# A change to a kernel

A Trainium2 kernel in raw Bass. Each change is traced through the code before it is run; then its result is given, and at the end why.

## The inputs

From the reference program:

~~~python
D_MODEL = 1024
BATCH = 1
SEQ = 1024
DEPTH = 1
DEC_BATCH = 8
DEC_SEQ = 8
PAST_LEN = 4096
PAGE_SIZE = 128
N_Q_HEADS = 8
N_KV_HEADS = 2
HEAD_DIM = 64
GQA_GROUP = N_Q_HEADS // N_KV_HEADS
WINDOW = 128
ATTN_BLOCK = WINDOW
ROPE_THETA = 10000.0
N_RET_HEADS = 4
RET_KEY_DIM = 128
RET_VAL_DIM = 256
RET_CHUNK = 128
RET_THETA = 10000.0
D_FF = ((8 * D_MODEL // 3 + 127) // 128) * 128
DEEPNORM_ALPHA = (2.0 * DEPTH) ** 0.25
DEEPNORM_BETA = (8.0 * DEPTH) ** -0.25
LN_EPS = 1e-5
GN_EPS = 1e-6
NEG_INF = -1e30
Q_W = N_Q_HEADS * HEAD_DIM
KV_W = N_KV_HEADS * HEAD_DIM
RQ_W = N_RET_HEADS * RET_KEY_DIM
RV_W = N_RET_HEADS * RET_VAL_DIM
IN_SPLITS = (Q_W, KV_W, KV_W, RQ_W, RQ_W, RV_W, RV_W, D_MODEL, D_MODEL)
VALUE_GROUPS = (2, 5)
N_IN = sum(IN_SPLITS)
kernel_name = 'hybrid_swa_sink_retention_macaron_deepnorm_step'
_drawn_inputs = setup_inputs
def setup_inputs(seed: int = 0) -> dict:
    key = jax.random.key(seed)
    ks = jax.random.split(key, 16)
    f32 = jnp.float32
    W = min(WINDOW, PAST_LEN)
    x_prompt = jax.random.normal(ks[0], (BATCH, SEQ, D_MODEL), f32)
    x_sample = jax.random.normal(ks[1], (DEC_BATCH, DEC_SEQ, D_MODEL), f32)
    cache_k = jax.random.normal(ks[2], (DEPTH, DEC_BATCH, W, N_KV_HEADS, HEAD_DIM), f32)
    cache_v = jax.random.normal(ks[3], (DEPTH, DEC_BATCH, W, N_KV_HEADS, HEAD_DIM), f32) * DEEPNORM_BETA
    state_ret = jax.random.normal(ks[4], (DEPTH, DEC_BATCH, N_RET_HEADS, RET_KEY_DIM, RET_VAL_DIM), f32) * 0.5
    ln_g = 1.0 + 0.02 * jax.random.normal(ks[5], (DEPTH, 3, D_MODEL), f32)
    ln_b = 0.02 * jax.random.normal(ks[6], (DEPTH, 3, D_MODEL), f32)
    ffn_wi = jax.random.normal(ks[7], (DEPTH, 2, D_MODEL, 2 * D_FF), f32) * (D_MODEL ** -0.5)
    ffn_wo = jax.random.normal(ks[8], (DEPTH, 2, D_FF, D_MODEL), f32) * (D_FF ** -0.5) * DEEPNORM_BETA
    col_scale = jnp.concatenate([jnp.full((w,), DEEPNORM_BETA if gi in VALUE_GROUPS else 1.0, f32) for gi, w in enumerate(IN_SPLITS)])
    w_in = jax.random.normal(ks[9], (DEPTH, D_MODEL, N_IN), f32) * (D_MODEL ** -0.5) * col_scale
    attn_sinks = jax.random.normal(ks[10], (DEPTH, N_Q_HEADS), f32)
    w_br_attn = jax.random.normal(ks[11], (DEPTH, Q_W, D_MODEL), f32) * (Q_W ** -0.5)
    w_br_ret = jax.random.normal(ks[12], (DEPTH, RV_W, D_MODEL), f32) * (RV_W ** -0.5)
    w_o = jax.random.normal(ks[13], (DEPTH, D_MODEL, D_MODEL), f32) * (D_MODEL ** -0.5) * DEEPNORM_BETA
    return {'x_prompt': x_prompt, 'x_sample': x_sample, 'cache_k': cache_k, 'cache_v': cache_v,
            'state_ret': state_ret, 'ln_g': ln_g, 'ln_b': ln_b, 'ffn_wi': ffn_wi, 'ffn_wo': ffn_wo,
            'w_in': w_in, 'attn_sinks': attn_sinks, 'w_br_attn': w_br_attn, 'w_br_ret': w_br_ret, 'w_o': w_o}
def setup_inputs(seed=0):
    import zlib
    import numpy as np
    out = dict(_drawn_inputs(seed))
    spreads = {}
    factors = {}
    for name, (base, spread) in spreads.items():
        noise = np.random.default_rng([zlib.crc32(name.encode()), seed]).standard_normal(out[name].shape)
        drawn = base * np.exp(spread * noise) if base else spread * noise
        out[name] = __import__('jax').numpy.asarray(drawn.astype(out[name].dtype))
    for name, factor in factors.items():
        out[name] = (out[name] * factor).astype(out[name].dtype)
    return out
~~~

## The kernel

This version passes the check below. Parts that the changes do not touch are left out, as marked.

~~~python
from contextlib import ExitStack
import numpy as np
import concourse.bass as bass
from concourse import mybir
F32 = mybir.dt.float32
FR = mybir.dt.float32r
ACT = mybir.ActivationFunctionType
ALU = mybir.AluOpType
AXX = mybir.AxisListType.X
P = 128
D = 1024
KT = D // P
DFF = 2816
NJ = DFF // P
NI = NJ // 2
SEQ, DB, DT = 1024, 8, 8
# ... lines 17 to 19 left out
SR = DB * DT
BANK = 512
HQ, HKV, HD = 8, 2, 64
# ... lines 23 to 25 left out
NG = 3
# ... lines 27 to 37 left out
for _n, _w in (("qa", 512), ("ka", 128), ("va", 128), ("qr", 512), ("kr", 512), ("vr", 1024), ("gr", 1024),
# ... lines 39 to 71 left out
def units_of(G):
    return [(t, h) for t in range(3 if G < NG - 1 else 2) for h in range(GQ // 2)]
def gates_before_attention(G):
    return 5 if G == NG - 1 else 4
def gate_bank(G, i):
    return 3 + (i + 1) % 3 if i < gates_before_attention(G) else 6 + i % 2
def build_timeline(G):
# ... lines 79 to 81 left out
    gates = [("GB", f) for f in range(KT)] + [("GA", f) for f in range(KT)]
    merge, unsigned = [], []
    def gate():
        k, f = gates.pop(0)
        due = [("MB", merge.pop(0))] if merge else []
        if k == "GB":
            merge.append(f)
        unsigned.append(("S" + k, f))
        return due + [(k, f)]
    def sigmoid():
        return unsigned.pop(0)
# ... lines 93 to 106 left out
    for t in range(3):
        s += gate() + [sigmoid()] + [("TRQ", t)] + ([("RQ", 2)] if t == 0 else [])
    nu = len(units_of(G))
    s += [("AS", 0)] + gate() + [("EX", 0), ("FIN", 0), ("AS", 1), sigmoid()] + gate() + [("EX", 1)]
    for u in range(nu):
        s += [("AP", u), sigmoid()]
        if u + 1 < nu or last:
            s.append(("FIN", u + 1))
        if u + 2 < nu:
            s += [("AS", u + 2)] + gate() + [("EX", u + 2), ("AV", u)]
        elif last and u + 2 == nu:
            s += [("SS", 0)] + gate() + [("EX", u + 2), ("AV", u)]
# ... lines 119 to 125 stand in the diff
    s += [("MB", f) for f in merge]
    s += [("A", 0), ("A", 1), ("A", 2), ("WO", 0), ("A", 3)]
    if last:
        s += [("WO", 1), ("EB", 0), ("EB", 1), ("WO", 2), ("EB", 2), ("EB", 3), ("UW", 0), ("WO", 3)]
    else:
        s += [("XT+", 0), ("WO", 1), ("XT+", 1), ("WO", 2), ("XT+", 2), ("WO", 3)]
# ... lines 132 to 136 left out
    for G in range(NG):
        for kind, x in build_timeline(G):
# ... lines 139 to 180 left out
def piece_sources(w):
# ... lines 182 to 184 left out
    for G_, kind, x, n in [(G, k, x, n) for k, G, x, n in TIMELINE]:
        for i in range(STAGE_PIECES.get(kind, 0)):
# ... lines 187 to 196 left out
            elif kind in ("GA", "GB"):
                out[n + i] = [(P, 0, cols(w["w_in"], OFF[kind.lower()] + x * P, P, 0, KT))]
# ... lines 199 to 213 left out
def hybrid_layer(nc, w, c, o):
    sources = piece_sources(w)
    RAW_AT = raw_counts(sources)
    with ExitStack() as ctx:
        def sem(name):
            return ctx.enter_context(nc.semaphore(name))
        def sb(name, cols, dt=F32, stack=ctx):
            return stack.enter_context(nc.sbuf_tensor(name, [P, cols], dt))
# ... lines 222 to 227 left out
        ident, fold = at("ident", 0, P), at("fold", P, SR)
# ... lines 229 to 244 left out
        ps = ctx.enter_context(nc.psum_tensor("ps", [P, 8 * BANK], F32))
# ... lines 246 to 261 left out
        xst, xst_d = at("xst", 204 * K, KT * SR), at("xst_d", 34 * K, 4 * SR)
# ... lines 263 to 294 left out
        kaT, va = stack("kaT", 4 * P), stack("va", 4 * P)
        oaT_hi, oaT_lo = stack("oaT_hi", 4 * TG, FR), stack("oaT_lo", 4 * TG, FR)
        a1 = top[0]
        kcT, vc = stack("kcT", DB * P), stack("vc", DB * P)
        prob = stack("prob", 2 * 1024)
        probT = stack("probT", 1024)
# ... lines 301 to 304 left out
        racc = stack("racc", KT * TG)
# ... lines 306 to 308 left out
        sig = stack("sig", KT * TG)
        raw = stack("raw", RAW * D)
        w_hi4, w_lo4 = stack("w_hi4", MSLOTS * D, FR), stack("w_lo4", MSLOTS * D, FR)
        xg_hi, xg_lo = stack("xg_hi", KT * TG, FR), stack("xg_lo", KT * TG, FR)
# ... lines 313 to 360 left out
            sem(n) for n in ("st_loaded", "qTm_ready", "kdm_ready", "su_done", "st_ready", "st_stored")]
        va_ready, ka_ready, trk_done, kaT_ready = [sem(n) for n in ("va_ready", "ka_ready", "trk_done", "kaT_ready")]
        qa_ready, trq_done, qaT_ready = sem("qa_ready"), sem("trq_done"), sem("qaT_ready")
        as_done, sm_read, nmx_ready, exp_done, p_ready = [sem(n) for n in ("as_done", "sm_read", "nmx_ready", "exp_done", "p_ready")]
        ap_done, pT_ready, av_done, oa_hi_ready, oa_lo_ready = [
            sem(n) for n in ("ap_done", "pT_ready", "av_done", "oa_hi_ready", "oa_lo_ready")]
        cache_loaded, kc_tr, kcT_ready = sem("cache_loaded"), sem("kc_tr"), sem("kcT_ready")
# ... lines 368 to 373 stand in the diff
        out_stored = sem("out_stored")
        y_stored = sem("y_stored")
        def wslot(n, lo):
            s = slot_of(n)
            return (w_lo4 if lo else w_hi4)[:, s * D:(s + 1) * D]
        def wait_affine(eng, k, t):
# ... lines 380 to 385 left out
        def bank(b, rows=P, off=0, n=BANK):
            return ps[0:rows, b * BANK + off:b * BANK + off + n]
        def split_hi(eng, n):
# ... lines 389 to 392 left out
            nc.scalar.activation(wslot(n, False), raw[:, s * D:(s + 1) * D], ACT.Copy).then_inc(hi_ready, 1)
# ... lines 394 to 405 left out
        def quad(b, n=P):
            return ps[:, b * BANK:b * BANK + 4 * n].rearrange("p (k c) -> p k c", k=4)
        def four(t, n=P):
            return t[:, 0:4 * n].rearrange("p (k c) -> p k c", k=4)
        def two_banks(b):
            return ps[:, b * BANK:(b + 2) * BANK]
# ... lines 412 to 452 left out
            return hs[:].rearrange("p (j c) -> p j c", c=SR)[:, j0:j1, :]
        def y_half(t, half):
            return y[0:rows_of(t), t * D + half * 512:t * D + (half + 1) * 512]
        def fold_bank(g):
            return 6 if g == UNITS - 1 else 7
        def down_bank(q, i):
# ... lines 459 to 464 stand in the diff
                for nkv in range(HKV):
                    src = ps[pr, 2 * BANK + nkv * 256:2 * BANK + (nkv + 1) * 256]\
                        .rearrange("p (b h s t) -> p h s b t", b=DB, h=2, s=2)[:, :, par]
                    out = dst[pr, 2 * nkv * TG:(2 * nkv + 2) * TG].rearrange("p (h c) -> p h c", h=2)[:, :, 2 * P:2 * P + SR]
                    yield par, nkv, src, out.rearrange("p h (b t) -> p h b t", b=DB)
        class Pace:
# ... lines 471 to 484 left out
        def _(sp):
# ... lines 486 to 491 left out
            def load_a(f, g, b):
# ... lines 493 to 496 left out
                c0 = (b // 2) * DFF + g * 2 * P
                dst = (wa11, wa12, wa21, wa22)[b]
                sp.dma_start(dst[:].rearrange("p (k n) -> p k n", k=4), wi[:, k0:k0 + 4, c0:c0 + 2 * P])\
# ... lines 500 to 568 left out
            sp.dma_start(xst[:].rearrange("p (k c) -> p k c", k=KT),
# ... lines 570 to 577 left out
            sp.wait_ge(m_ready, KT * NG)
# ... lines 579 to 595 left out
        def _(pool):
# ... lines 597 to 607 left out
            def load_ln_rows(k, g_rows, b_rows, loaded):
                pool.dma_start(g_rows[:], w["ln_g"][0, k:k + 1, :].to_broadcast([P, D])).then_inc(loaded, 16)
                pool.dma_start(b_rows[:], w["ln_b"][0, k:k + 1, :].to_broadcast([P, D])).then_inc(loaded, 16)
# ... lines 611 to 635 left out
            def combos(p):
                if p >= 2:
                    pool.wait_ge(xb_done, blocks_made(LATE[-1], p - 2))
                elif p == 0:
                    pool.wait_ge(m_ready, KT * NG)
# ... lines 641 to 764 left out
        def _(act):
# ... lines 766 to 768 left out
            act.dma_start(ident[:], c["ident"]).then_inc(squares_loaded, 16)
            act.dma_start(fold[:], c["fold"]).then_inc(squares_loaded, 16)
            def xT_evac(v, t, dst, width, col):
# ... lines 772 to 775 left out
                nc.scalar.activation(out, pair, ACT.Copy).then_inc(xT_hi_ready, 1)
# ... lines 777 to 781 left out
            def copy(dst, src, sem_):
                nc.scalar.activation(dst, src, ACT.Copy).then_inc(sem_, 1)
# ... lines 784 to 982 left out
            for kind, G, x, n in TIMELINE:
# ... lines 984 to 990 left out
                elif kind == "P":
# ... lines 992 to 995 left out
                    for t in range(3 if G < NG - 1 else 2):
                        R = rows_of(3 * G + t)
                        if G == NG - 1 and t == 1:
                            act.wait_ge(piece_used, n + 4)
                            nc.scalar.activation(tA[0:SR, 2 * DK:4 * DK], bank(2, SR, 0, 2 * DK), ACT.Copy)\
                                .then_inc(low_copied, 1)
                            nc.scalar.activation(v_r[0:SR, (3 * (g % 2) + 2) * DV:(3 * (g % 2) + 3) * DV],
                                                 bank(2, SR, 2 * DK, DV), ACT.Copy).then_inc(low_copied, 1)
                        act.wait_ge(rope_src, 3 * g + t + 1)
                        dst = v_r[0:R, (3 * (g % 2) + t) * DV:(3 * (g % 2) + t + 1) * DV]
                        ins = nc.scalar.activation(dst, bank(t, R, 2 * DK, DV), ACT.Copy)
                    ins.then_inc(v_ready, 1)
                elif kind == "G2":
# ... lines 1009 to 1011 left out
                    for t0, nt, R in parts_of(G):
                        src = ps[0:R, 3 * BANK:6 * BANK].rearrange("p (t c) -> p t c", t=3)[:, t0:t0 + nt, 0:DV]
# ... lines 1014 to 1019 left out
                elif kind == "TR":
# ... lines 1021 to 1023 left out
                    nc.scalar.activation(qT[:, 0:TGn], bank(0, n=TGn), ACT.Copy).then_inc(qkT_ready, 1)
                    nc.scalar.activation(kT[:, 0:TGn], bank(1, n=TGn), ACT.Copy).then_inc(qkT_ready, 1)
                elif kind == "PVQ":
# ... lines 1027 to 1029 left out
                    for i, (t0, nt, R) in enumerate(parts_of(G)):
                        ins = nc.scalar.activation(orow[0:R, t0 * DV:(t0 + nt) * DV],
                                                   ps[0:R, 6 * BANK + t0 * DV:6 * BANK + (t0 + nt) * DV], ACT.Copy,
                                                   scale=qdec_t[0:R, HR * i + x:HR * i + x + 1])
                    ins.then_inc(o_ready, 1)
                elif kind == "T":
                    act.wait_ge(t_done, g + 1)
                    b = 4 if x < HR - 1 else 6
                    src = ps[:, b * BANK:(b + 2) * BANK].rearrange("p (e c) -> p e c", e=2)[:, :, 0:TGn]
                    dst = orT_hi[:].rearrange("p (e c) -> p e c", e=2)[:, :, 0:TGn]
                    nc.scalar.activation(dst, src, ACT.Copy).then_inc(or_hi_ready, 1)
                elif kind in ("SGB", "SGA"):
                    act.wait_ge(piece_used, gate_piece[G, kind[1:], x] + 1)
                    b = gate_bank(G, x + (KT if kind == "SGA" else 0))
                    if kind == "SGA":
                        act.wait_ge(mb_done, KT * G + x + 1)
# ... lines 1046 to 1048 left out
                elif kind == "KVA":
                    act.wait_ge(ka_ready, G + 1)
                    if G == 0:
                        act.wait_ge(prev_zeroed, 2)
                    link(nc.scalar.activation(va[:, 0:P], va_prev[:], ACT.Copy))
                    for t0, nt, R in parts_of(G)[:1]:
                        src = ps[0:R, 3 * BANK:6 * BANK].rearrange("p (t c) -> p t c", t=3)[:, t0:t0 + nt, P:2 * P]
                        dst = va[0:R, P:].rearrange("p (t c) -> p t c", t=3)[:, t0:t0 + nt, :]
                        ins = nc.scalar.activation(dst, src, ACT.Copy)
                    ins.then_inc(va_ready, 1)
                    if G < NG - 1:
                        act.wait_ge(va_ready, G + 1)
                        link(nc.scalar.activation(va_prev[:], va[:, 3 * P:4 * P], ACT.Copy))
                elif kind == "TRK":
                    act.wait_ge(trk_done, G + 1)
                    link(nc.scalar.activation(kaT[:, 0:P], ka_prev[:], ACT.Copy))
                    nc.scalar.activation(kaT[:, P:P + TGn], bank(5, n=TGn), ACT.Copy).then_inc(kaT_ready, 1)
                    if G < NG - 1:
                        act.wait_ge(kaT_ready, G + 1)
                        link(nc.scalar.activation(ka_prev[:], kaT[:, 3 * P:4 * P], ACT.Copy))
                elif kind == "TRQ":
# ... lines 1070 to 1077 left out
                    nc.scalar.activation(dst, src, ACT.Copy).then_inc(qaT_ready, 1)
                elif kind == "KC":
                    act.wait_ge(kc_tr, 1)
                    nc.scalar.activation(kcT[:], ps[:, 6 * BANK:8 * BANK], ACT.Copy).then_inc(kcT_ready, 1)
                elif kind == "EX":
# ... lines 1083 to 1086 left out
                    wd = 2 * WIN if x < len(units_of(G)) else 192
                    pb = prob[:, (u % 2) * 1024:(u % 2) * 1024 + 4 * wd]
# ... lines 1089 to 1094 left out
                elif kind in ("AP", "SP"):
                    u = n_unit[0] if kind == "SP" else (len(units_of(0)) * G + x + 1)
                    act.wait_ge(ap_done, u)
                    if u >= 2:
                        act.wait_ge(av_done, u - 1)
                    if kind == "AP":
                        nc.scalar.activation(probT[:], ps[:, 0:2 * BANK], ACT.Copy).then_inc(pT_ready, 1)
# ... lines 1102 to 1113 stand in the diff
                        continue
                    nc.scalar.activation(oaT_hi[:].rearrange("p (k c) -> p k c", k=4)[:, :, t * P:t * P + R],
                                         bank(2).rearrange("p (k c) -> p k c", k=4)[:, :, 0:R], ACT.Copy).then_inc(oa_hi_ready, 1)
                elif kind == "A":
                    act.wait_ge(m_ready, KT * G + 2 * x + 2)
                    if x >= 3:
                        wo_n = [nn for kk, gg, xx, nn in TIMELINE if (kk, gg, xx) == ("WO", G, x - 3)][0]
# ... lines 1121 to 1123 left out
                    nc.scalar.activation(dst, src, ACT.Copy).then_inc(m_hi_ready, 1)
# ... lines 1125 to 1154 left out
        def _(dve):
# ... lines 1156 to 1165 left out
            def xT_evac(v, t, dst_hi, dst_lo, width, col):
                R = rows_of(t)
                dve.wait_ge(xT_hi_ready, v + 1)
                pair = ps[:, xt_base(v) * BANK:][:, 0:KT * P].rearrange("p (k c) -> p k c", k=KT)[:, :, 0:R]
# ... lines 1170 to 1491 left out
            def sample_out(f, half):
# ... lines 1493 to 1574 left out
            nc.vector.memset(ka_prev[:], 0.0).then_inc(prev_zeroed, 1)
            nc.vector.memset(va_prev[:], 0.0).then_inc(prev_zeroed, 1)
# ... lines 1577 to 1596 left out
            for kind, G, x, n in TIMELINE:
                g = HR * G + x
                TGn = tokens_of(G)
                last_group = G == NG - 1
# ... lines 1601 to 1657 left out
                elif kind == "SKV":
# ... lines 1659 to 1685 left out
                    if last_group:
# ... lines 1687 to 1689 left out
                        tt(kdec_m[0:SR, 0:4 * DK].rearrange("p (b c) -> p b c", b=4),
                           kdec[0:SR, (3 * (g % 2) + 2) * DK:(3 * (g % 2) + 3) * DK].unsqueeze(1).to_broadcast([SR, 4, DK]),
                           batch_rows[0:SR, 0:4].unsqueeze(2).to_broadcast([SR, 4, DK]), ALU.mult).then_inc(kdm_ready, 2)
# ... lines 1693 to 1723 left out
                elif kind == "T":
                    dve.wait_ge(or_hi_ready, g + 1)
                    b = 4 if x < HR - 1 else 6
                    src = ps[:, b * BANK:(b + 2) * BANK].rearrange("p (e c) -> p e c", e=2)[:, :, 0:TGn]
# ... lines 1728 to 1730 left out
                elif kind == "B":
                    for f in range(KT):
                        if f < KT - 1:
# ... lines 1734 to 1750 left out
                elif kind == "KVA":
                    dve.wait_ge(piece_used, n + 2)
                    for t in range(3):
                        R = rows_of(3 * G + t)
                        src = bank(3 + t, R, 0, P)
                        if R == SR:
                            fold_halves(va[0:SR, 3 * P:4 * P], 3 + t, P, P)
                            src = tA[0:SR, 2 * P:3 * P]
                            link(fold_halves(src, 3 + t, 0, P))
                        a3, b3 = rope(G, R, src, t, cs_att, HD // 2, HKV)
                        av = a3.rearrange("p (q s) c -> p q s c", s=2)
                        bv = b3.rearrange("p (q s) c -> p q s c", s=2)
                        ov = ka[0:R, t * P:(t + 1) * P].rearrange("p (q s c) -> p q s c", s=2, c=HD // 2)
# ... lines 1764 to 1769 left out
                elif kind == "RQ":
# ... lines 1771 to 1777 left out
                    if R == SR:
                        src = prob[0:SR, 1024:1024 + BANK]
                        link(fold_halves(src, t, 0, BANK))
                    a3, b3 = rope(G, R, src, t, cs_att, HD // 2, HQ)
# ... lines 1782 to 1787 left out
                elif kind in ("AS", "SS"):
# ... lines 1789 to 1791 left out
                    pb = prob[:, (u % 2) * 1024:(u % 2) * 1024 + 4 * wd]
# ... lines 1793 to 1798 left out
                    if kind == "AS":
                        t, h = units_of(G)[x]
                        msk = att_mask[:, 256:512] if (G or t) else att_mask[:, 0:256]
                        ins = nc.vector.scalar_tensor_tensor(
                            out=p3, in0=ps[:, 3 * BANK:5 * BANK].rearrange("p (q c) -> p q c", q=4), scalar=HD ** -0.5,
                            in1=msk.unsqueeze(1).to_broadcast([P, 4, 256]), op0=ALU.mult, op1=ALU.add)
                        snk = sinks[:, h * 4:h * 4 + 4]
                    else:
                        for nkv in range(HKV):
                            ins = nc.vector.scalar_tensor_tensor(
                                out=pb[:, nkv * 384:(nkv + 1) * 384], in0=bank(3 + nkv, n=384), scalar=HD ** -0.5,
# ... lines 1810 to 1816 left out
                    else:
                        s2 = sinks_s[:, 0:HKV].unsqueeze(2).to_broadcast([P, 2, 2])
# ... lines 1819 to 1822 left out
                elif kind == "FIN":
                    u = len(units_of(0)) * G + x
                    wd = 192 if last_group and x == len(units_of(G)) else 2 * WIN
                    p3 = prob[:, (u % 2) * 1024:(u % 2) * 1024 + 4 * wd].rearrange("p (q c) -> p q c", q=4)
                    s0 = 4 * (u % 2)
                    den_, rden_ = den[:, s0:s0 + 4], rden[:, s0:s0 + 4]
                    dve.wait_ge(exp_done, u + 1)
# ... lines 1830 to 1840 stand in the diff
                        continue
                    hi = fr(oaT_hi[:].rearrange("p (k c) -> p k c", k=4)[:, :, t * P:t * P + R])
                    lo = oaT_lo[:].rearrange("p (k c) -> p k c", k=4)[:, :, t * P:t * P + R]
                    tt(lo, bank(2).rearrange("p (k c) -> p k c", k=4)[:, :, 0:R], hi, ALU.subtract).then_inc(oa_lo_ready, 1)
                elif kind == "A":
                    dve.wait_ge(piece_used, n + 1)
                    dve.wait_ge(sig_done, 16 * (G + 1))
                    b0 = 0 if x % 2 == 0 else 3
                    pair = [t[:, 2 * x * TG:(2 * x + 2) * TG].rearrange("p (f c) -> p f c", f=2)[:, :, 0:TGn] for t in (sig, racc)]
                    prod = ps[:, b0 * BANK:(b0 + 2) * BANK].rearrange("p (f c) -> p f c", f=2)[:, :, 0:TGn]
# ... lines 1851 to 1860 left out
                elif kind == "WO":
                    for q in range(6):
# ... lines 1863 to 1875 left out
                        if last_group and x == 3:
# ... lines 1877 to 1912 left out
        def _(pe):
            mm = nc.tensor.matmul
            def three(out, a_hi, a_lo, b_hi, b_lo, first, last):
                mm(out, a_hi, b_hi, start=first, stop=False)
                mm(out, a_hi, b_lo, start=False, stop=False)
                return mm(out, a_lo, b_hi, start=False, stop=last)
            def xT_pe(v, t):
# ... lines 1920 to 1923 left out
                base = xt_base(v) * BANK
                for k in range(KT):
                    ins = nc.tensor.transpose(ps[:, base + k * P:base + k * P + R], y[0:R, t * D + k * P:t * D + (k + 1) * P],
                                              ident[0:R, 0:R])
                ins.then_inc(xt_done, 1)
            def block(ci, p):
# ... lines 1930 to 1936 left out
                b = block_bank(ci, p) * BANK
                for k in range(4):
                    ins = nc.tensor.transpose(ps[:, b + k * P:b + (k + 1) * P], src[:, k * P:(k + 1) * P], ident[:])
                ins.then_inc(xb_done, 1)
            def early(p):
                if p == 0:
                    pe.wait_ge(m_ready, KT * NG)
# ... lines 1944 to 1950 left out
            def first_half(f, i, half):
# ... lines 1952 to 1959 left out
                for k in range(4):
                    c0 = k * 2 * P + half * P
# ... lines 1962 to 1982 left out
            def plain_unit():
                for n, (wi, xi, b) in enumerate(PLAIN):
# ... lines 1985 to 1989 left out
                    for k in range(4):
# ... lines 1991 to 1995 left out
                        for j in range(2):
                            c0 = k * 2 * P + j * P
# ... lines 1998 to 2029 left out
            def up_product(f, g, i):
# ... lines 2031 to 2056 left out
                for j in range(2):
                    for k in range(4):
                        if f == 0 and g == 1 and i >= 2 and j == 0:
                            pe.wait_ge(xb_lo, chunk_split(i, k))
                        c0 = k * 2 * P + j * P
                        xs = slice(k * HALF, (k + 1) * HALF)
                        ins = three(bank(b0 + j), u_hi[s][:, c0:c0 + P], u_lo[s][:, c0:c0 + P],
# ... lines 2064 to 2071 left out
            def down_tile(f, q, i, k, s):
# ... lines 2073 to 2085 left out
                c0 = i * P
                return three(bank(down_bank(q, i)), h_hi[s][:, c0:c0 + P], h_lo[s][:, c0:c0 + P], b_hi[s][:], b_lo[s][:],
                             k == 0, k == KD - 1)
            def down_sample(f, q, k, s):
# ... lines 2090 to 2100 left out
                mm(bank(7), lhs, b_hi[s][:], start=(k == 0 and q != 4), stop=False)
                return mm(bank(7), lhs, b_lo[s][:], start=False, stop=(k == KD - 1 and q != 3))
            def fold_half(f, half):
                pe.wait_ge(es_ready, 3 * f + (3 if half else 2))
                mm(bank(7, SR), fold[:], (es_a if half else es_b)[:], start=True, stop=True).then_inc(fold8_done, 1)
# ... lines 2106 to 2150 left out
            def token_major(n, npieces, kper, width, b0, G, first=0, tile=None):
                for i in range(first, first + npieces):
                    pe.wait_ge(lo_ready, n + i + 1 - first)
                    wh, wl = wslot(n + i - first, False), wslot(n + i - first, True)
                    for kk in range(kper):
                        k = i * kper + kk
                        for t in range(3):
                            R = rows_of(3 * G + t)
                            a = k * TG + t * P
                            if R == SR:
                                out, pair = bank(b0 + t, P, 0, width), xg_hi[:, a:a + 2 * SR]
                                mm(out, pair, wh[:, kk * width:(kk + 1) * width], start=k == 0, stop=False)
                                ins = mm(out, pair, wl[:, kk * width:(kk + 1) * width], start=False, stop=k == KT - 1)
                                continue
                            ins = three(bank(b0 + t, R, 0, width), xg_hi[:, a:a + R], xg_lo[:, a:a + R],
                                        wh[:, kk * width:(kk + 1) * width], wl[:, kk * width:(kk + 1) * width],
                                        k == 0, k == KT - 1)
# ... lines 2168 to 2178 stand in the diff
            for kind, G, x, n in TIMELINE:
                g = HR * G + x
                TGn = tokens_of(G)
                last_group = G == NG - 1
                if kind == "XT":
                    pe.wait_ge(m_ready, KT * (G - 1) + min(2 * x + 6, KT))
# ... lines 2185 to 2212 left out
                elif kind == "G2":
                    if last_group:
                        pe.wait_ge(v_folded, x + 1)
                    token_major(n, 1, 4, DV, 3, G, 1)
                elif kind == "TR":
                    pe.wait_ge(rope_read, g + 1)
                    pe.wait_ge(v_ready, g + 1)
                    for s in range(2):
                        for t in range(3):
                            R = rows_of(3 * G + t)
                            ins = nc.tensor.transpose(bank(s, P, t * P, R),
                                                      qk[0:R, t * 2 * DK + s * DK:t * 2 * DK + (s + 1) * DK], ident[0:R, 0:R])
                    ins.then_inc(tr_done, 1)
                elif kind == "SKV":
# ... lines 2227 to 2229 left out
                    if g:
                        pe.wait_ge(o_ready, g)
                        if last_group and x:
                            pe.wait_ge(st_ready, 2 * x)
                    for t in range(3):
                        R = rows_of(3 * G + t)
                        ins = mm(bank(6, R, t * P, R), kT[:, t * P:t * P + R], qT[:, t * P:t * P + R], start=True, stop=True)
# ... lines 2237 to 2240 left out
                    for t in range(2):
                        ins = mm(bank(7, P, t * DV, DV), kdec[:, kb + t * DK:kb + (t + 1) * DK], v_r[:, vb + t * DV:vb + (t + 1) * DV],
                                 start=True, stop=True)
                    ins.then_inc(kv_done, 1)
                    if not last_group:
                        pe.wait_ge(gs_ready, g + 1)
                        mm(bank(3, P, 0, DV), kdec[:, kb + 2 * DK:kb + 3 * DK], v_r[:, vb + 2 * DV:vb + 3 * DV],
                           start=True, stop=True).then_inc(kv_done, 1)
                elif kind == "PVQ":
# ... lines 2250 to 2253 left out
                    for t in range(3):
                        R = rows_of(3 * G + t)
                        sample = last_group and t == 2
                        out = ps[0:R, 6 * BANK + t * DV:6 * BANK + (t + 1) * DV]
                        no_state = G == 0 and t == 0
                        ins = mm(out, pt_r[0:R, t * P:t * P + R], v_r[0:R, vb + t * DV:vb + (t + 1) * DV],
                                 start=True, stop=no_state)
                        if sample:
                            pe.wait_ge(qTm_ready, x + 1)
                            pe.wait_ge(st_loaded, 16 * (x + 1))
                            for j in range(4):
                                for r in range(2):
                                    b, cols = 4 * r + j, j * SR + 32 * r
                                    ins = mm(out[32 * r:32 * r + 32], qT_m[:, cols:cols + 32], st[:, b * DV:(b + 1) * DV],
                                             start=False, stop=(j == 3))
                        elif not no_state:
                            state = rst[:, slot * DV:(slot + 1) * DV] if t == 0 else r12[:, (t - 1) * DV:t * DV]
                            ins = mm(out, qT[:, t * P:t * P + R], state, start=False, stop=True)
                    ins.then_inc(pvq_done, 1)
                elif kind in ("SUa", "SUb"):
# ... lines 2274 to 2280 left out
                    for b in range(2):
                        kb = (2 * half + b) * DK
                        for r in range(2):
                            rows = slice(32 * r, 32 * r + 32)
                            ins = mm(bank(6 + r, P, b * DV, DV), kdec_m[rows, kb:kb + DK], v_r[rows, vb + 2 * DV:vb + 3 * DV],
                                     start=True, stop=True)
                    ins.then_inc(su_done, 1)
                elif kind == "T":
# ... lines 2289 to 2291 left out
                    elif last_group:
                        pe.wait_ge(st_ready, 2 * HR)
                    for e in range(2):
                        for t in range(3):
                            R = rows_of(3 * G + t)
                            ins = nc.tensor.transpose(bank((4 if x < HR - 1 else 6) + e, P, t * P, R), orow[0:R, t * DV + e * P:t * DV + (e + 1) * P],
                                                      ident[0:R, 0:R])
                    ins.then_inc(t_done, 1)
                elif kind == "B":
                    pe.wait_ge(lo_ready, n + 2)
                    pe.wait_ge(or_lo_ready, g + 1)
                    for f in range(KT):
# ... lines 2304 to 2307 left out
                        for e in range(2):
                            fs = slice(f * P, (f + 1) * P)
                            ins = three(bank([2, 0, 1][f % 3], n=TGn), wslot(n + e, False)[:, fs], wslot(n + e, True)[:, fs],
                                        orT_hi[:, e * TG:e * TG + TGn], orT_lo[:, e * TG:e * TG + TGn], e == 0, e == 1)
                        if f < KT - 1:
                            ins.then_inc(b_done, 1)
                    ins.then_inc(piece_used, 2)
                elif kind in ("GB", "GA"):
# ... lines 2316 to 2320 left out
                    i = x + (KT if kind == "GA" else 0)
                    nb = gates_before_attention(G)
                    if i == nb:
                        pe.wait_ge(or_lo_ready, HR * (G + 1))
                        if last_group:
                            pe.wait_ge(kcT_ready, 1)
                    if i >= nb + 2:
# ... lines 2328 to 2334 stand in the diff
                elif kind == "KVA":
                    pe.wait_ge(sig_done, 16 * G + gates_before_attention(G))
                    token_major(n, 2, 4, 256, 3, G)
                elif kind == "TRK":
                    pe.wait_ge(ka_ready, G + 1)
                    pe.wait_ge(va_ready, G + 1)
                    for t in range(3):
                        R = rows_of(3 * G + t)
                        ins = nc.tensor.transpose(bank(5, P, t * P, R), ka[0:R, t * P:(t + 1) * P], ident[0:R, 0:R])
                    ins.then_inc(trk_done, 1)
                elif kind == "TRQ":
# ... lines 2346 to 2349 left out
                    for q in range(GQ):
                        ins = nc.tensor.transpose(bank(3 + x, P, q * P, R), qa[0:R, (x % 2) * 512 + q * P:(x % 2) * 512 + (q + 1) * P],
                                                  ident[0:R, 0:R])
                    ins.then_inc(trq_done, 1)
                elif kind == "KC":
                    pe.wait_ge(cache_loaded, 32)
                    pe.wait_ge(or_lo_ready, HR * NG)
                    for b in range(DB):
                        ins = nc.tensor.transpose(ps[:, 6 * BANK + b * P:6 * BANK + (b + 1) * P], prob[:, b * P:(b + 1) * P], ident[:])
                    ins.then_inc(kc_tr, 1)
                elif kind == "AS":
                    t, h = units_of(G)[x]
                    u = len(units_of(0)) * G + x
# ... lines 2363 to 2366 left out
                    for par in range(2):
                        for nkv in range(HKV):
                            pr = slice(nkv * HD, (nkv + 1) * HD)
                            q = 2 * h + par
                            ins = mm(bank(3 + nkv, P, par * 256, 256), qaT[pr, t * 512 + q * P:t * 512 + (q + 1) * P],
                                     kaT[pr, t * P:(t + 2) * P], start=True, stop=True)
                    ins.then_inc(as_done, 1)
                elif kind == "AP":
                    u = len(units_of(0)) * G + x
# ... lines 2376 to 2379 left out
                    for q in range(8):
                        ins = nc.tensor.transpose(ps[:, q * P:(q + 1) * P], prob[:, pb + q * P:pb + (q + 1) * P], ident[:])
                    ins.then_inc(ap_done, 1)
                elif kind == "AV":
                    t, h = units_of(G)[x]
                    u = len(units_of(0)) * G + x
                    pe.wait_ge(pT_ready, u + 1)
                    if h == 0 and 3 * G + t:
                        pe.wait_ge(oa_lo_ready, 3 * G + t)
                    for nkv in range(HKV):
                        for s in range(2):
                            for par in range(2):
                                j = 2 * nkv + par
                                out = ps[par * HD:(par + 1) * HD, 2 * BANK + (2 * nkv + h) * P:2 * BANK + (2 * nkv + h + 1) * P]
                                ins = mm(out, va[:, (t + s) * P + nkv * HD:(t + s) * P + (nkv + 1) * HD],
                                         probT[:, (2 * j + s) * P:(2 * j + s + 1) * P], start=(s == 0), stop=(s == 1))
                    ins.then_inc(av_done, 1)
                elif kind == "SS":
                    u = len(units_of(0)) * G + 4
# ... lines 2399 to 2401 left out
                    for bh in range(2):
                        for nkv in range(HKV):
                            pr = slice(nkv * HD, (nkv + 1) * HD)
                            for b4 in range(4):
                                b = bh * 4 + b4
                                lhs = qaT[pr, 2 * 512 + b * GQ * DT:2 * 512 + (b + 1) * GQ * DT]
                                o0 = (3 + nkv) * BANK + bh * 192
                                mm(ps[32 * b4:32 * b4 + 32, o0:o0 + P], lhs, kcT[pr, b * P:(b + 1) * P], start=True, stop=True)
                                ins = mm(ps[32 * b4:32 * b4 + 32, o0 + P:o0 + P + SR], lhs, kaT[pr, 3 * P:3 * P + SR],
                                         start=True, stop=True)
                    ins.then_inc(as_done, 1)
                elif kind == "SP":
                    u = len(units_of(0)) * G + 4
                    pe.wait_ge(p_ready, u + 1)
                    pe.wait_ge(pT_ready, u)
                    pb = (u % 2) * 1024
                    for q in range(4):
                        nc.tensor.transpose(bank(0, P, q * P, P), prob[:, pb + q * 192:pb + q * 192 + P], ident[:])
                    for q in range(4):
                        ins = nc.tensor.transpose(bank(1, SR, q * P, P), prob[:, pb + q * 192 + P:pb + (q + 1) * 192], ident[:])
                    ins.then_inc(ap_done, 1)
# ... lines 2423 to 2442 stand in the diff
                    if x == 0:
                        pe.wait_ge(oa_lo_ready, 3 * G + 3)
                        pe.wait_ge(pT_ready, 6 * G + (6 if not last_group else 5))
                    if x == 2:
                        pe.wait_ge(m_ready, KT * G + 2)
                    if x == 3:
                        pe.wait_ge(m_ready, KT * G + 4)
                    b0 = 0 if x % 2 == 0 else 3
                    for f2 in range(2):
                        for k in range(4):
                            cs = slice(k * 256 + f2 * P, k * 256 + (f2 + 1) * P)
# ... lines 2454 to 2492 left out
def shape_constants():
    f4 = np.float32
    c = {"ident": np.eye(P, dtype=f4), "fold": np.concatenate([np.eye(SR, dtype=f4)] * 2, 0)}
    e_att = (np.arange(0, HD, 2) / HD).astype(f4).astype(np.float64)
# ... lines 2497 to 2525 left out
    for bh in range(2):
        ms[:, bh, :P] = np.where(i[None, :] > row_t[:, None], 0.0, NEG)
        ms[:, bh, P:] = np.where((b[None, :] == (bh * 4 + row_b)[:, None]) & (t[None, :] <= row_t[:, None]), 0.0, NEG)
# ... lines 2529 to 2535 left out
_OUTS = [("y_prompt", (1, SEQ, D)), ("y_sample", (DB, DT, D)), ("kcp", (1, 1, WIN, HKV, HD)), ("vcp", (1, 1, WIN, HKV, HD)),
         ("rp", (1, 1, HR, DK, DV)), ("kcs", (1, DB, WIN, HKV, HD)), ("vcs", (1, DB, WIN, HKV, HD)),
# ... lines 2538 to 2566 left out
~~~

## The check

Each version is built for the chip and then run in the instruction-level simulator with its race detector on. The run must end, and the outputs must be finite and agree with the reference within bounds. A version can fail by a data race, a semaphore race, a deadlock, NaN or inf, wrong values, a read of memory that it has not written, or a refusal by the build. The simulator fills memory that was never written with NaN and refuses most reads of bytes that still belong to an earlier tile.

## Change 1, to the kernel above

~~~diff
--- before.py
+++ after.py
@@ -119,7 +119,7 @@
         else:
             s += gate() + [("AV", u)]
     if last:
-        s += [("SP", 0), sigmoid()] + gate() + [("SV", 0)]
+        s += [("SP", 0), sigmoid()] + gate() + [sigmoid(), ("SV", 0)] + gate() + [("SVT", 0)]
     while gates:
         s += [sigmoid()] + gate()
     s += [sigmoid() for _ in tuple(unsigned)]
@@ -368,6 +368,7 @@
         m_ready, m_hi_ready, m_lo_ready = sem("m_ready"), sem("m_hi_ready"), sem("m_lo_ready")
         wo_done, wacc_done = sem("wo_done"), sem("wacc_done")
         prev_zeroed = sem("prev_zeroed")
+        os_ready = prev_zeroed
         gs_folded = sem("gs_folded")
         low_copied, v_folded = sem("low_copied"), sem("v_folded")
         qkv_tile, rope_src = sem("qkv_tile"), sem("rope_src")
@@ -459,6 +460,9 @@
             return (4 * q + i) % 7
         def halves(b, off, n):
             return bank(b, SR, off, n), ps[SR:2 * SR, b * BANK + off:b * BANK + off + n]
+        def sample_out_copy(v):
+            src = bank(0, n=4 * HD).rearrange("p (q d) -> p q d", q=4)
+            return prob[:, 1024:1024 + 8 * HD].rearrange("p (q v d) -> p q v d", q=4, v=2)[:, :, v], src
         def sample_heads(dst):
             for par in range(2):
                 pr = slice(par * HD, (par + 1) * HD)
@@ -1102,12 +1106,16 @@
                     else:
                         nc.scalar.activation(probT[:, 0:512], bank(0), ACT.Copy)
                         nc.scalar.activation(probT[0:SR, 512:1024], bank(1, SR), ACT.Copy).then_inc(pT_ready, 1)
-                elif (kind == "AV" and x % 2 == 1) or kind == "SV":
-                    u = len(units_of(0)) * G + x + 1 if kind == "AV" else len(units_of(0)) * G + 5
+                elif kind == "SV":
+                    act.wait_ge(av_done, len(units_of(0)) * G + 5)
+                    dst, src = sample_out_copy(0)
+                    nc.scalar.activation(dst, src, ACT.Copy).then_inc(os_ready, 1)
+                elif (kind == "AV" and x % 2 == 1) or kind == "SVT":
+                    u = len(units_of(0)) * G + x + 1 if kind == "AV" else len(units_of(0)) * G + 6
                     t = x // 2 if kind == "AV" else 2
                     R = rows_of(3 * G + t)
                     act.wait_ge(av_done, u)
-                    if kind == "SV":
+                    if kind == "SVT":
                         for par, nkv, src, dst in sample_heads(oaT_hi):
                             ins = nc.scalar.activation(dst, src, ACT.Copy)
                         ins.then_inc(oa_hi_ready, 1)
@@ -1830,11 +1838,15 @@
                     link(tt(den_, rsum[:, s0:s0 + 4], es[:, s0:s0 + 4], ALU.add))
                     link(nc.vector.reciprocal(rden_, den_))
                     tt(p3, p3, rden_.unsqueeze(2).to_broadcast([P, 4, wd]), ALU.mult).then_inc(p_ready, 1)
-                elif (kind == "AV" and x % 2 == 1) or kind == "SV":
+                elif kind == "SV":
+                    dve.wait_ge(av_done, len(units_of(0)) * G + 5)
+                    dst, src = sample_out_copy(1)
+                    nc.vector.tensor_copy(dst, src).then_inc(os_ready, 1)
+                elif (kind == "AV" and x % 2 == 1) or kind == "SVT":
                     t = x // 2 if kind == "AV" else 2
                     R = rows_of(3 * G + t)
                     dve.wait_ge(oa_hi_ready, 3 * G + t + 1)
-                    if kind == "SV":
+                    if kind == "SVT":
                         for (par, nkv, src, hi), (_, _, _, lo) in zip(sample_heads(oaT_hi), sample_heads(oaT_lo)):
                             ins = tt(lo, src, fr(hi), ALU.subtract)
                         ins.then_inc(oa_lo_ready, 1)
@@ -2168,11 +2180,19 @@
                             if tile and k == KT - 1 and t < 2:
                                 ins.then_inc(tile, 1)
                     ins.then_inc(piece_used, 1)
-            def gate(n, b, G):
+            def sample_out_transposes(G):
+                pe.wait_ge(os_ready, 2 + 2)
+                pe.wait_ge(oa_lo_ready, 3 * G + 2)
+                for q in range(4):
+                    ins = nc.tensor.transpose(bank(2, P, q * P, P), prob[:, 1024 + q * P:1024 + (q + 1) * P], ident[:])
+                ins.then_inc(av_done, 1)
+            def gate(n, b, G, sample_out=False):
                 TGn = tokens_of(G)
                 pe.wait_ge(lo_ready, n + 1)
                 wh, wl = wslot(n, False), wslot(n, True)
                 for k in range(KT):
+                    if sample_out and k == 3:
+                        sample_out_transposes(G)
                     ins = three(bank(b, n=TGn), wh[:, k * P:(k + 1) * P], wl[:, k * P:(k + 1) * P],
                                 xg_hi[:, k * TG:k * TG + TGn], xg_lo[:, k * TG:k * TG + TGn], k == 0, k == KT - 1)
                 ins.then_inc(piece_used, 1)
@@ -2328,7 +2348,7 @@
                         pe.wait_ge(sig_done, 16 * G + i - 1)
                     elif 3 <= i < nb:
                         pe.wait_ge(sig_done, 16 * G + i - 2)
-                    gate(n, gate_bank(G, i), G)
+                    gate(n, gate_bank(G, i), G, last_group and i == 2 * KT - 1)
                 elif kind == "QA":
                     pe.wait_ge(racc_done, 8 * HR * (G + 1))
                     token_major(n, 4, 2, 512, 0, G)
@@ -2423,20 +2443,16 @@
                 elif kind == "SV":
                     u = len(units_of(0)) * G + 4
                     pe.wait_ge(pT_ready, u + 1)
-                    pe.wait_ge(oa_lo_ready, 3 * G + 2)
                     pe.wait_ge(cache_loaded, 32)
-                    for par in range(2):
-                        for q in range(4):
-                            nkv, bh = q // 2, q % 2
-                            c0 = 2 * BANK + q * P
-                            rows = slice(par * HD, (par + 1) * HD)
-                            mm(ps[rows, c0:c0 + P], va[0:SR, 3 * P + nkv * HD:3 * P + (nkv + 1) * HD],
-                               probT[0:SR, 512 + q * P:512 + (q + 1) * P], start=True, stop=False)
-                            for b4 in range(4):
-                                b = bh * 4 + b4
-                                ins = mm(ps[rows, c0 + b4 * 32:c0 + (b4 + 1) * 32],
-                                         vc[:, b * P + nkv * HD:b * P + (nkv + 1) * HD],
-                                         probT[:, q * P + b4 * 32:q * P + (b4 + 1) * 32], start=False, stop=(b4 == 3))
+                    for q in range(4):
+                        nkv, bh = q // 2, q % 2
+                        out = bank(0, P, q * HD, HD)
+                        mm(out, probT[0:SR, 512 + q * P:512 + (q + 1) * P], va[0:SR, 3 * P + nkv * HD:3 * P + (nkv + 1) * HD],
+                           start=True, stop=False)
+                        for b4 in range(4):
+                            b = bh * 4 + b4
+                            ins = mm(out[32 * b4:32 * b4 + 32], probT[:, q * P + b4 * 32:q * P + (b4 + 1) * 32],
+                                     vc[:, b * P + nkv * HD:b * P + (nkv + 1) * HD], start=False, stop=True)
                     ins.then_inc(av_done, 1)
                 elif kind == "A":
                     pe.wait_ge(lo_ready, n + 1)
~~~

### Trace

1. Hunks in order.
 - `build_timeline`: the last group's tail gains a `sigmoid()` before `("SV", 0)`, one more `gate()` after it, and a new event `("SVT", 0)`.
 - Semaphores: `os_ready = prev_zeroed` is an alias.
 - `sample_out_copy(v)`: destination `prob[:, 1024:1536]` viewed as (q, v, d) at v; source bank 0, columns 0 to 255.
 - ACT: new `SV` copies v=0 and increments `os_ready`; the old evacuation moves to `SVT` with `av_done` +6.
 - DVE: new `SV` copies v=1 and increments `os_ready`; the old low part moves to `SVT`.
 - PE: `sample_out_transposes` writes bank 2 from `prob` inside a gate at k == 3; `gate` takes a flag, true for the last group and i == 15.
 - PE `SV`: products go to bank 0 with probT stationary; the `oa_lo_ready` wait leaves.

2. Is i == 15 really the gate between `SV` and `SVT`? There are 16 gates. Printed trips for the last group are three with TRQ, two before the unit loop, two at u=0 and 1, one with `SS` at u=2, one in the `else` at u=3, and two in the new tail: 11. `KVA` waits `sig_done` for `16 * G + gates_before_attention(G)`, and that function gives 5 here, which agrees with 5 gates in the omitted part. 5 + 11 = 16, so the final gate is i = 15. The `while gates` loop then has nothing left.

3. Can `unsigned.pop(0)` be empty at the extra sigmoid? Fifteen gates have been placed by then. With 5 sigmoids before `KVA`, printed ones add 3, 1, 4 and 1, giving 14; the extra is the fifteenth. Python evaluates the concatenation left to right, so the gate precedes it. The pop finds an entry.

4. Counts on `av_done`. Units per group are 6, 6, 4, so 16 AVs precede; PE `SV` makes 17 and the transposes make 18. ACT and DVE `SV` wait for 12 + 5 = 17, ACT `SVT` for 12 + 6 = 18. `pT_ready` is 16 + 1 = 17 after SP, matching PE's `u + 1` with u = 16. All agree.

5. Could the alias let a wait pass early? Two DVE memsets give 2, which is what ACT's G == 0 `KVA` wait needs. The third and fourth increments come from ACT and DVE `SV`, both behind `av_done` 17, which itself depends on ACT work issued long after that wait. PE waits for `2 + 2`, the full total, so no subset satisfies it. Any other wait on `prev_zeroed` lies in omitted lines.

6. New `SV` products. For q = 0, b4 = 0: the first product is probT[0:64, 512:640] transposed times va[0:64, 384:448], shape [128, 64], start=True over bank 0's four quadrants. Then probT[:, 0:32] transposed times vc[:, 0:64] lands on partitions 0 to 31 with start=False. The middle case b4 = 2 lands on 64 to 95. For q = 3, bh = 1, nkv = 1, b4 = 3: b = 7, partitions 96 to 127, columns 192 to 255. Does the next q's start spoil an earlier q? It clears bits of the bank, but the Trainium skill's PSUM page says data stays, and the earlier q is already complete. Nothing is lost.

7. Bank 0's previous use was the SP transpose, read by ACT into `probT`. PE waits `pT_ready` 17, incremented on the second SP copy, after the bank 0 copy on the same FIFO engine. Bank 0's next writer is `A`, which waits `oa_lo_ready` for 9; that follows `SVT`, which follows `os_ready` 4.

8. `prob[:, 1024:1536]`: who used it last? Unit 15 (odd) used that half; its AP transposes are on PE ahead of `SV`, and PE completes matmuls in order, so `av_done` 17 covers them. The SP unit u = 16 uses columns 0 to 767, disjoint. All 512 columns get written: v = 0 by ACT, v = 1 by DVE, 64 of every 128 each. The transposes follow the wait for 4. No unwritten byte is read.

9. Layout. Transposing prob block q gives bank 2 rows 0 to 63 = d and rows 64 to 127 = d again, columns the probT column within q. `sample_heads` reads rows `par * HD` and columns `nkv * 256` as (b h s t). With q = 2*nkv + bh, that is the layout the old products wrote, both halves identical. Values agree.

10. Bank 2 reuse: the last AV pair is evacuated when `oa_lo_ready` reaches 8, and `pe.wait_ge(oa_lo_ready, 3 * G + 2)` is 8. The wait was moved with the bank.

11. Does PE waiting mid-gate close a cycle? It needs ACT and DVE `SV`. ACT's preceding sigmoid needs the fourteenth index gate, already issued before `SV`; DVE needs `av_done` 17. Neither needs gate 15 by the printed lines. The pacing of weight splits is omitted and is not judged. Transposes into bank 2 leave bank 7's accumulation bits alone: gate 15's bank is 6 + 15 % 2 = 7.

12. Bank 0 readers. ACT:
 `act.wait_ge(av_done, len(units_of(0)) * G + 5)` then activation from `bank(0, n=4 * HD)`.
 DVE:
 `dve.wait_ge(av_done, len(units_of(0)) * G + 5)` then `tensor_copy` from the same source.
 Does anything order these two? Both wait for 17 on the same semaphore. Each increments `os_ready`, but only PE waits on that. ACT does not wait for DVE's copy, and DVE does not wait for ACT's. Program order does not help, as the engines differ. Both read all 128 partitions of bank 0, so the same bank and all four quadrants.

13. Is read against read a conflict? The Trainium skill's PSUM page states that any two different engines among TensorE, ScalarE and VectorE on one bank and quadrant collide, ScalarE read with VectorE read included, with wrong data mostly returned. The rest of the kernel fits that: ACT in `P` reads columns from 2*DK of bank t only after `rope_src`, although DVE's source there would be other columns; `KVA` on ACT waits `ka_ready` before reading columns P to 2P of banks DVE read at 0 to P. Other shared evacuations run high part first, then low part behind a semaphore. The new pair is the one printed place with two engines released together on one bank.

14. Does timing keep them apart? ACT's sigmoid before `SV` and DVE's earlier work end at times no line fixes against each other. With both idle, one increment releases both. Nothing guarantees separation.

15. Weighing. Arithmetic, layout, counts, slots and the alias hold on the printed lines. The remaining fault is the unordered ACT and DVE access to PSUM bank 0 in `SV`, which a race detector that covers bank conflicts should report. The doubt is whether the detector counts two reads. The forecast is a PSUM bank conflict.

Verdict before the run: it fails with a data race (chance of passing: 36 in 100).

### Result

The version failed with a data race.

~~~text
PsumBankConflict: PSUM bank conflict (core 0): Activation READ(ps) and the earlier DVE READ(ps) both use PSUM bank 0, partitions 0-31, and nothing orders them: the earlier instruction is DVE instruction #1646 and engine Activation is only synchronized with DVE instructions through #1642.
Prior Instruction I-8126 : DVE TensorCopy wait:S[av_done]>=17 out=[dt.float32@prob_set+1088:[[2048, 128], [128, 4], [1, 64]]] in=[dt.float32@ps_set:[[4096, 128], [1, 256]]]  update:S[prev_zeroed]++1
Current Instruction I-3930 : ACT Activation wait:S[av_done]>=17 out=[dt.float32@prob_set+1024:[[2048, 128], [128, 4], [1, 64]]] in=[dt.float32@ps_set:[[4096, 128], [1, 256]], 0, 1, 0] func=ActivationFunctionType.Copy  update:S[prev_zeroed]++1
~~~

## Trying a fix

Step 12 found this fault: both engines are released by `av_done` 17 alone. DVE #1646 (I-8126) and Activation I-3930 read PSUM bank 0, partitions 0-31, while Activation knows DVE only through #1642. DVE must wait for ACT's `os_ready` increment, the third.

~~~diff
--- before.py
+++ after.py
@@ -1841,4 +1841,5 @@
                 elif kind == "SV":
                     dve.wait_ge(av_done, len(units_of(0)) * G + 5)
+                    dve.wait_ge(os_ready, 2 + 1)
                     dst, src = sample_out_copy(1)
                     nc.vector.tensor_copy(dst, src).then_inc(os_ready, 1)
~~~

The two memsets and ACT's copy supply the only three increments possible before DVE's wait, since DVE's own fourth follows it, so bank 0 is read by one engine at a time. The total of four for PE is unchanged. ACT's printed work before `SV` needs nothing that DVE does after it, so no printed cycle arises. The risks are left-out pacing of the splits and a second fault hidden by this one, such as wrong values in the new layout. Chance of passing: 86 in 100.

The patched version passed the check.

The run confirms that the added wait orders the two reads of bank 0 in `SV`, and that nothing behind them fails in the simulator; the patched version was not run on a chip. The patch cures the fault. It gives up the overlap of the two copies and keeps the rest of the change. DVE's `av_done` wait is now implied by the new one.

## Why change 1 failed

The deciding rule is on the Trainium skill's PSUM page: two different engines may not access one bank and 32-partition quadrant together, two reads included.

In the kernel before the change, `SV` had DVE wait `oa_hi_ready`, incremented by ACT's evacuation, so the two reads took turns.

Results on a chip would be at risk if the reads overlap: the page measured ScalarE and VectorE reads raising `PSUM_COLLISION`, readers mostly getting wrong data. This kernel on a chip: not run.

The trace in hindsight. The forecast was right. Steps 12 to 14 decided it, and they hold.

Recounted: 11 printed gates and 5 earlier make 16; units are 6 + 6 + 4 = 16; `av_done` reaches 17, then 18.

Step 2 inferred the five early gates from the `KVA` wait, since those timeline lines are left out. Steps 5 and 11 also stopped at omitted lines.

Step 15's doubt is settled: the checker counts two reads. The passing run also shows, in the simulator, that the layout, the alias and the mid-gate transposes work in the patched version. The trace named no second fault.

To carry over. When a change lets two of TensorE, ScalarE and VectorE use one PSUM bank and quadrant, as in an evacuation split between ScalarE and VectorE, check whether a chain of waits orders the two accesses, even if both only read.
